# A change to a kernel

A Trainium2 kernel in raw Bass. Each change is traced through the code before it is run; then its result is given, and at the end why.

## The inputs

From the reference program:

~~~python
D_MODEL = 2048
BATCH = 1
SEQ = 256
DEPTH = 1
MIX_WIDTH = D_MODEL
ATT_HEAD_DIM = 128
ATT_WIDTH = MIX_WIDTH // 2
ATT_HEADS = ATT_WIDTH // ATT_HEAD_DIM
MOBA_BLOCK = 256
MOBA_TOPK = 3
Q_BLOCK = 128
REL_BUCKETS = 32
REL_MAX_DIST = 128
SSM_WIDTH = MIX_WIDTH - ATT_WIDTH
SSM_HEAD_DIM = 64
SSM_HEADS = SSM_WIDTH // SSM_HEAD_DIM
SSM_GROUPS = 2
SSM_STATE = 128
SSM_CONV = 4
SSD_CHUNK = 128
CONV_CH = SSM_WIDTH + 2 * SSM_GROUPS * SSM_STATE
IN_PROJ = 3 * ATT_WIDTH + SSM_WIDTH + CONV_CH + SSM_HEADS
PEER_HEADS = 8
PEER_NKEYS = 128
PEER_EXPERTS = PEER_NKEYS * PEER_NKEYS
PEER_QDIM = 256
PEER_TOPK = 16
PEER_TOKEN_BLOCK = 128
EPS = 1e-6
kernel_name = 'hybrid_moba_ssd_peer_layer'
_drawn_inputs = setup_inputs
def setup_inputs(seed: int = 0) -> dict:
    key = jax.random.key(seed)
    ks = jax.random.split(key, 18)
    f32 = jnp.float32
    def nrm(k, shape, sc):
        return jax.random.normal(k, shape, f32) * sc
    x = nrm(ks[0], (BATCH, SEQ, D_MODEL), 1.0)
    attn_norm = 1.0 + nrm(ks[1], (DEPTH, D_MODEL), 0.02)
    w_in = nrm(ks[2], (DEPTH, D_MODEL, IN_PROJ), D_MODEL ** -0.5)
    conv_w = nrm(ks[3], (DEPTH, SSM_CONV, CONV_CH), SSM_CONV ** -0.5)
    conv_b = nrm(ks[4], (DEPTH, CONV_CH), 0.01)
    dt0 = jnp.exp(jax.random.uniform(ks[5], (DEPTH, SSM_HEADS), f32)
                  * (math.log(0.1) - math.log(1e-3)) + math.log(1e-3))
    dt_bias = dt0 + jnp.log(-jnp.expm1(-dt0))
    a_log = jnp.log(jax.random.uniform(ks[6], (DEPTH, SSM_HEADS), f32, 1.0, 16.0))
    d_skip = 1.0 + nrm(ks[7], (DEPTH, SSM_HEADS), 0.1)
    rel_bias = nrm(ks[8], (REL_BUCKETS, ATT_HEADS), 0.5)
    attn_out_norm = 1.0 + nrm(ks[9], (DEPTH, ATT_WIDTH), 0.02)
    ssm_out_norm = 1.0 + nrm(ks[10], (DEPTH, SSM_WIDTH), 0.02)
    w_out = nrm(ks[11], (DEPTH, MIX_WIDTH, D_MODEL), MIX_WIDTH ** -0.5)
    ffn_norm = 1.0 + nrm(ks[12], (DEPTH, D_MODEL), 0.02)
    peer_wq = nrm(ks[13], (DEPTH, D_MODEL, PEER_HEADS * PEER_QDIM), D_MODEL ** -0.5)
    peer_subkeys = nrm(ks[14], (DEPTH, PEER_HEADS, 2, PEER_NKEYS, PEER_QDIM // 2), (PEER_QDIM // 2) ** -0.5)
    peer_u = nrm(ks[15], (DEPTH, PEER_EXPERTS, D_MODEL), D_MODEL ** -0.5)
    peer_v = nrm(ks[16], (DEPTH, PEER_EXPERTS, D_MODEL), PEER_HEADS ** -0.5)
    final_norm = 1.0 + nrm(ks[17], (D_MODEL,), 0.02)
    return {'x': x, 'attn_norm': attn_norm, 'w_in': w_in, 'conv_w': conv_w, 'conv_b': conv_b,
            'dt_bias': dt_bias, 'a_log': a_log, 'd_skip': d_skip, 'rel_bias': rel_bias,
            'attn_out_norm': attn_out_norm, 'ssm_out_norm': ssm_out_norm, 'w_out': w_out,
            'ffn_norm': ffn_norm, 'peer_wq': peer_wq, 'peer_subkeys': peer_subkeys,
            'peer_u': peer_u, 'peer_v': peer_v, 'final_norm': final_norm}
def setup_inputs(seed=0):
    import zlib
    import numpy as np
    out = dict(_drawn_inputs(seed))
    spreads = {}
    factors = {'conv_b': 4.391,
     'attn_out_norm': 10.166,
     'ssm_out_norm': 10.099,
     'ffn_norm': 10.088,
     'final_norm': 7.943}
    for name, (base, spread) in spreads.items():
        noise = np.random.default_rng([zlib.crc32(name.encode()), seed]).standard_normal(out[name].shape)
        drawn = base * np.exp(spread * noise) if base else spread * noise
        out[name] = __import__('jax').numpy.asarray(drawn.astype(out[name].dtype))
    for name, factor in factors.items():
        out[name] = (out[name] * factor).astype(out[name].dtype)
    return out
~~~

## The kernel

This version passes the check below. Parts that the changes do not touch are left out, as marked.

~~~python
from contextlib import ExitStack
import numpy as np
import concourse.bass as bass
from concourse import mybir
ALU = mybir.AluOpType
ACT = mybir.ActivationFunctionType
AX_X = mybir.AxisListType.X
F32 = mybir.dt.float32
F32R = mybir.dt.float32r
U32 = mybir.dt.uint32
I32 = mybir.dt.int32
P = 128
D = 2048
T = 256
TH = T // P
NC = D // P
# ... lines 17 to 19 left out
SSM_HEADS = 16
# ... lines 21 to 24 left out
KEYS = 128
PH = 8
TOP = 16
# ... lines 28 to 30 left out
IN_TILES = 44
STAGES = {"in": IN_TILES, "out": NC, "q": NC, "u": KEYS, "v": KEYS}
PIECES = 4
PCOLS = NC * P // 2
XT, PROJ, CONVT, MIX, SCR = 0, 4096, 15360, 18432, 22528
# ... lines 36 to 41 stand in the diff
BIAS_UP = SEG
VN, SC0, SC1, PT = XN, XW, MIX, PROJ
MHI, MLO = PROJ, PROJ + 4096
X1T, SQ1, X1G = MIX, SCR, SCR + 4096
QT, SCORES, SUBK, X1 = PROJ, PROJ + 4096, XT, SCR
SCORES2, TOPV, TOPI, TOPIF, CAND, CAND2 = 12288, 12416, 12928, 13440, 13952, 18048
ONEHOT, PICKV, POS, POSF, KEEP = 2048, 27136, 27392, 27648, 28160
G1, G2, GMIX, CONVW, CONVB, DTB, ALOG, DSK = 0, 16, 32, 48, 96, 108, 124, 140
# ... lines 50 to 64 left out
def layer(nc, x_t, w_in, w_dt, w_out, w_q, subkeys, u_tab, v_tab, smalls_in, rel_bias,
          selectors, final_gain, out):
    scratch_bias = nc.dram_tensor("scratch_bias", (HEADS, T + P - 1), F32, kind="Internal").ap()
    scratch_x1 = nc.dram_tensor("scratch_x1", (P, TH * D), F32, kind="Internal").ap()
    scratch_h = nc.dram_tensor("scratch_h", (KEYS, P, T), F32, kind="Internal").ap()
    stage_src = {"in": w_in, "out": w_out, "q": w_q, "u": u_tab, "v": v_tab}
    base, at = {}, 0
    for name, slabs in STAGES.items():
        base[name] = at
        at += 2 * slabs
    ctx = ExitStack()
    with ctx:
        def sb(name, shape, dt=F32):
            return ctx.enter_context(nc.sbuf_tensor(name, shape, dt))
        def sem(name):
            return ctx.enter_context(nc.semaphore(name))
        arena = sb("arena", [P, ARENA])
# ... lines 82 to 87 stand in the diff
        w_hi = sb("w_hi", [P, 2, PCOLS], F32R)
# ... lines 89 to 99 stand in the diff
        ps = ctx.enter_context(nc.psum_tensor("ps", [P, 8, 512], F32))
        h_in = hot1[:, 0:4, :].rearrange("p (a b) k -> p a (b k)", a=2)
        act_f = hot2[:, 0:4, :].rearrange("p (a b) k -> p a (b k)", a=2)
        def cols(a, n, m=None):
            v = arena[:, a:a + n]
            return v if m is None else v.rearrange("p (a b) -> p a b", b=m)
        xt, xg = cols(XT, 4096, T), cols(XG, 4096, T)
# ... lines 107 to 109 left out
        x1t, sq1 = cols(X1T, 4096, T), cols(SQ1, 4096, T)
# ... lines 111 to 113 left out
        x_hi_f, x_lo_f, m_hi_f = (v[:, :, :].bitcast(F32) for v in (x_hi, x_lo, m_hi))
        flat = ps[:, :, :].rearrange("p b n -> p (b n)")
        A, B, C = 1024, 2048, 3072
        x_landed = [sem(f"x_landed{n}") for n in range(4)]
        smalls_landed = sem("smalls_landed")
        wdt_landed = sem("wdt_landed")
# ... lines 120 to 131 left out
        evacuated = sem("evacuated")
        pool_chain = sem("pool_chain")
        consts_ready = sem("consts_ready")
        xg_ready = sem("xg_ready")
        sq_ready = sem("sq_ready")
# ... lines 137 to 140 left out
        factor_ready = sem("factor_ready")
        x_hi_ready = sem("x_hi_ready")
        x_lo_ready = sem("x_lo_ready")
# ... lines 144 to 150 left out
        qk_ready = sem("qk_ready")
        negmax_ready = sem("negmax_ready")
        exp_ready = sem("exp_ready")
        probs_ready = sem("probs_ready")
        pt_ready = sem("pt_ready")
# ... lines 156 to 163 stand in the diff
        cs_ready = sem("cs_ready")
        conv_step = sem("conv_step")
        conv_ready = sem("conv_ready")
        silu_ready = sem("silu_ready")
        skip_ready = sem("skip_ready")
# ... lines 169 to 181 left out
        grown = sem("grown")
        m_ready = sem("m_ready")
        y_ready = sem("y_ready")
        y_added = sem("y_added")
        zsilu_ready = sem("zsilu_ready")
# ... lines 187 to 192 stand in the diff
        gate_sub = sem("gate_sub")
        gate_exp = sem("gate_exp")
        picks_ready = sem("picks_ready")
        picks_t_ready = sem("picks_t_ready")
        route_ready = sem("route_ready")
        scaled = sem("scaled")
        gelu_done = sem("gelu_done")
        h_stored = sem("h_stored")
        hot1_ready = sem("hot1_ready")
        hot2_ready = sem("hot2_ready")
        weighed = sem("weighed")
        gates_ready = sem("gates_ready")
        gates_copied = sem("gates_copied")
        h_landed = [sem(f"h_landed{n}") for n in range(2)]
        acted = sem("acted")
        a_hi_ready = sem("a_hi_ready")
# ... lines 209 to 217 left out
        def linker(eng, chain):
            n = [0]
            def chained(ins):
                n[0] += 1
                ins.then_inc(chain, 1)
            def settle():
                eng.wait_ge(chain, n[0])
            def link(ins):
                chained(ins)
                settle()
            return link, chained, settle
        def pairs(eng, pair, first, end):
# ... lines 230 to 232 left out
            if end - first > 1:
                with eng.Fori(first, end) as i:
# ... lines 235 to 238 left out
        @block.sync
        def _(sp):
            def load(src, slab, u):
                sp.dma_start(raw[:, u, :], src[slab, :, (u % 2) * PCOLS:(u % 2 + 1) * PCOLS]) \
# ... lines 243 to 249 stand in the diff
                    break
                with sp.Fori(1 if name == "in" else 0, slabs // 2) as i:
# ... lines 252 to 266 stand in the diff
            def load_h(n, a):
                sp.dma_start(h_in[:, a, :], scratch_h[n]).then_inc(h_landed[a], 16)
            for u in range(PIECES):
# ... lines 270 to 277 stand in the diff
                load_h(a, a)
            with sp.Fori(1, KEYS // 2) as i:
                for u in range(PIECES):
                    sp.wait_ge(lo_ready, i * PIECES + (base["v"] + u - PIECES + 1))
                    load(v_tab, i * 2 + u // 2, u)
                    if u % 2:
                        sp.wait_ge(acted, i * 2 + (u // 2 - 1))
                        load_h(i * 2 + u // 2, u // 2)
            for th in range(TH):
                sp.wait_ge(final_ready, th + 1)
                sp.dma_start(out[th * P:(th + 1) * P, :], cols(8192 + th * D, D)).then_inc(stored, 16)
            sp.wait_ge(stored, 16 * TH)
        @block.gpsimd
        def _(pool):
            link, _, _ = linker(pool, pool_chain)
            pool.memset(ones, 1.0).then_inc(consts_ready, 1)
            link(pool.memset(ident[:, :], 0.0))
            pool.affine_select(out=ident[:, :], in_=ident[:, :], compare_op=ALU.not_equal, fill=1.0,
                               base=0, pattern=[[-1, P]], channel_multiplier=1).then_inc(consts_ready, 1)
            link(pool.memset(tri, 1.0))
            pool.affine_select(out=tri, in_=tri, compare_op=ALU.is_ge, fill=0.0,
                               base=0, pattern=[[1, P]], channel_multiplier=-1).then_inc(consts_ready, 1)
            link(pool.memset(future, 0.0))
            pool.affine_select(out=future, in_=future, compare_op=ALU.is_ge, fill=-BIG,
                               base=0, pattern=[[1, P]], channel_multiplier=-1).then_inc(consts_ready, 1)
            link(pool.iota(hot1[:, 0, :].bitcast(I32), pattern=[[1, P]], base=0, channel_multiplier=0))
            pool.tensor_copy(iota_f[:, :], hot1[:, 0, :].bitcast(I32)).then_inc(consts_ready, 1)
            link(pool.memset(flip, 0.0))
            pool.affine_select(out=flip, in_=flip, compare_op=ALU.not_equal, fill=1.0,
                               base=1 - P, pattern=[[1, P]], channel_multiplier=1).then_inc(consts_ready, 1)
# ... lines 308 to 310 left out
            toeplitz = bass.AP(tensor=scratch_bias.tensor, offset=0,
# ... lines 312 to 315 left out
            pool.tensor_tensor(cols(XW, 1024, HD), cols(XN, 1024, HD),
                               dts[:, 4, 0:16].unsqueeze(2).broadcast_to([P, 16, HD]), ALU.mult) \
                .then_inc(xw_ready, 1)
            pool.wait_ge(ssq_ready, 1)
# ... lines 320 to 325 stand in the diff
            pool.dma_start(scratch_x1, cols(X1, TH * D)).then_inc(x1_saved, 16)
            def weigh(g, ready):
                pool.wait_ge(hot2_ready, ready)
                pool.tensor_tensor(hot2[:, :, :], hot2[:, :, :],
                                   route[:, 2, :].rearrange("p (g k) -> p g k", k=8)[:, g, :]
                                   .unsqueeze(2).broadcast_to([P, 8, KEYS]), ALU.mult).then_inc(weighed, 1)
            weigh(0, 1)
            with pool.Fori(1, NG) as g:
# ... lines 334 to 336 left out
            pool.dma_start(cols(0, TH * D), scratch_x1).then_inc(tail_landed, 16)
            pool.dma_start(cols(TH * D, D), final_gain.partition_broadcast(P)).then_inc(tail_landed, 16)
        @block.scalar
        def _(act):
            def hi(b, i, u):
                act.wait_ge(raw_landed[u], i * 16 + 16 * (b // PIECES + 1))
                if not (isinstance(i, int) and b + i * PIECES + u < 2):
                    act.wait_ge(w_hi_used, i * PIECES + (b + u - 1))
                    act.wait_ge(lo_ready, i * PIECES + (b + u - 1))
                act.activation(w_hi[:, u % 2, :], raw[:, u, :], ACT.Copy).then_inc(hi_ready, 1)
            def root(k, v, r):
                act.wait_ge(mean_ready, k + 1)
                act.activation(r, v, ACT.Ln).then_inc(ln_ready, 1)
                act.wait_ge(ln_ready, k + 1)
                act.activation(r, r, ACT.Exp, scale=-0.5).then_inc(root_ready, 1)
            act.dma_start(smalls[:, :], smalls_in).then_inc(smalls_landed, 16)
            act.dma_start(cols(WDT, 256), w_dt).then_inc(wdt_landed, 16)
# ... lines 354 to 376 stand in the diff
                    n = (p - 18) // 2
                    act.wait_ge(bias_flipped, n + 1)
                    act.activation(cols(BIAS + n * 1024, 1024), flat[:, C:C + 1024], ACT.Copy).then_inc(bias_copied, 1)
                if p == 22:
# ... lines 381 to 386 left out
                if p in (26, 27):
                    n = p - 26
                    act.wait_ge(xs_t_ready, n + 1)
                    act.activation(cols(XN + n * 1024, 1024), flat[:, (A, B)[n]:(A, B)[n] + 1024], ACT.Copy) \
                       .then_inc(xs_copied, 1)
                if p == 32:
                    act.wait_ge(bc_ready, 1)
                    act.activation(cols(BN, 256), flat[:, C:C + 256], ACT.Copy).then_inc(bc_copied, 1)
                    act.activation(cols(CB, 512), flat[:, C + 512:C + 1024], ACT.Copy).then_inc(bc_copied, 1)
                if p == 36:
                    act.wait_ge(state_ready, 1)
                    act.activation(cols(PREV, 1024), flat[:, B:B + 1024], ACT.Copy).then_inc(state_copied, 1)
                n, at = (p - SSD_AT) // SSD_STEP, (p - SSD_AT) % SSD_STEP
                if n in (2, 3) and at == 3:
# ... lines 401 to 403 left out
                    act.activation(cols(CE, 1024), flat[:, A:A + 1024], ACT.Exp).then_inc(grow_ready, 1)
# ... lines 405 to 423 left out
                if p in (ATT_AT + 1, ATT_AT + 2):
# ... lines 425 to 428 left out
                    act.activation(cols(CONVT + n * 1024, 1024), flat[:, (A, B)[n]:(A, B)[n] + 1024], ACT.Square) \
                       .then_inc(sq_ready, 1)
                if p == ATT_AT + 3:
                    act.wait_ge(evacuated, Z0 + 4)
                    act.activation(proj[:, Z0:Z0 + 4, :], proj[:, Z0:Z0 + 4, :], ACT.Silu).then_inc(zsilu_ready, 1)
            def square_y(g):
                act.wait_ge(gated_y, g + 1)
                dst = cols(CONVT + (2048 if g == 0 else 0), 1024)
                if g == 1:
                    act.wait_ge(ssq_ready, 2)
                act.activation(dst, cols(MIX + 2048 + g * 1024, 1024), ACT.Square).then_inc(sq_ready, 1)
            def m_upper(c0, c1, k):
                act.wait_ge(normed, k)
                act.activation(m_hi[:, c0:c1, :], mix[:, c0:c1, :], ACT.Copy).then_inc(m_hi_ready, 1)
# ... lines 443 to 447 left out
            act.wait_ge(evacuated, IN_TILES)
# ... lines 449 to 455 left out
            def take_x1(s, ring):
                act.wait_ge(x1g_ready, s + 1)
                act.activation(x_hi[:, s, :], cols(X1G + ring * T, T), ACT.Copy).then_inc(x_hi_ready, 1)
                act.activation(sq1[:, s, :], x1t[:, s, :], ACT.Square).then_inc(sq_ready, 1)
            def out_pair(i):
                for u in range(PIECES):
                    if isinstance(i, int) and i == 0 and u < 2:
                        continue
                    hi(b, i, u)
                    if isinstance(i, int) and i == 0 and u == 3:
                        take_x1(0, 0)
                    elif u % 2 and not (isinstance(i, int) and i == 0):
                        take_x1(i * 2 + (u // 2 - 1), (u // 2 + 1) % 2)
            pairs(act, out_pair, 0, NC // 2)
            b = base["q"]
            for u in range(2):
                hi(b, 0, u)
            take_x1(NC - 1, 1)
            root(4, cols(CAND, T), factor2)
            for u in range(2, PIECES):
                hi(b, 0, u)
            def plain_pair(i):
                for u in range(PIECES):
                    hi(b, i, u)
# ... lines 480 to 488 stand in the diff
                if u % 2 == 0 and not (isinstance(i, int) and i == 0):
                    gelu(i * 2 + (u // 2 - 2), u // 2)
            for p in range(16):
                u_piece(p // PIECES, p % PIECES)
                if 5 <= p < 13:
                    n = p - 5
                    dst = (SCORES if n < 4 else X1) + n % 4 * 1024
                    act.wait_ge(side_ready, n + 1)
                    act.activation(cols(dst, 1024), flat[:, (A, B, C)[n % 3]:(A, B, C)[n % 3] + 1024], ACT.Copy) \
# ... lines 498 to 502 left out
            for u in range(PIECES):
# ... lines 504 to 507 left out
                if u == 3:
                    act.wait_ge(picks_t_ready, 1)
                    act.activation(route[:, :, :], flat[:, A:A + 768].rearrange("p (a b) -> p a b", b=T),
                                   ACT.Copy).then_inc(route_ready, 1)
            u_pair(GATES_AT)
            act.wait_ge(x1_saved, 16)
            with act.Fori(GATES_AT + 1, GATES_AT + 1 + NG) as i:
                for u in range(PIECES):
                    u_piece(i, u)
                    if u == 2:
                        act.wait_ge(gates_ready, i - GATES_AT)
                        act.activation(G_by_token[:, i - (GATES_AT + 1), :, :],
                                       flat[:, A:A + 1024].rearrange("p (k i) -> p k i", i=KEYS), ACT.Copy) \
                           .then_inc(gates_copied, 1)
            pairs(act, u_pair, GATES_AT + 1 + NG, KEYS // 2)
            b = base["v"]
            def v_pair(i):
                for u in range(PIECES):
                    hi(b, i, u)
                    if u % 2 == 0:
                        act.wait_ge(acted, i * 2 + (u // 2 + 1))
                        act.wait_ge(w_used, i * PIECES + (b + u - 2))
                        act.activation(x_hi[:, u // 2, :], act_f[:, u // 2, :], ACT.Copy).then_inc(a_hi_ready, 1)
            for n in range(2):
                hi(b, 0, n)
                gelu(KEYS - 2 + n, n)
            for n in range(2):
                act.wait_ge(acted, n + 1)
                act.wait_ge(w_used, b)
                act.activation(x_hi[:, n, :], act_f[:, n, :], ACT.Copy).then_inc(a_hi_ready, 1)
            hi(b, 0, 2)
            hi(b, 0, 3)
            pairs(act, v_pair, 1, KEYS // 2)
            for th in range(TH):
                act.wait_ge(final_y, th + 1)
                act.activation(cols(16384 + th * D, D), cols(8192 + th * D, D), ACT.Square,
                               accum_out=dts[:, 2, th:th + 1]).then_inc(final_sq, 1)
            act.wait_ge(final_mean, 1)
            act.activation(dts[:, 1, 0:TH], dts[:, 3, 0:TH], ACT.Ln).then_inc(final_ln, 1)
            act.wait_ge(final_ln, 1)
            act.activation(dts[:, 1, 0:TH], dts[:, 1, 0:TH], ACT.Exp, scale=-0.5).then_inc(final_root, 1)
        @block.tensor
        def _(pe):
            def ssq(need, tiles, dst):
                pe.wait_ge(sq_ready, need)
                for c, tile in enumerate(tiles):
                    last = pe.matmul(dst, ones, tile, start=(c == 0), stop=(c == len(tiles) - 1))
                last.then_inc(ssq_ready, 1)
            def piece(b, i, u, xh, xl):
                first = isinstance(i, int) and b == 0 and i == 0
                if u % 2 == 0 and not first:
                    pe.wait_ge(evacuated, i * 2 + (b // 2 + u // 2 - 1))
                pe.wait_ge(hi_ready, i * PIECES + (b + u + 1))
                dst = ps[:, u // 2, 0:T]
# ... lines 562 to 568 left out
                for c in range(NC // 2):
                    last = pe.matmul(dst, w_lo[:, u % 2, c * P:(c + 1) * P], xh[:, c0 + c, :],
                                     start=False, stop=(c0 + c == NC - 1))
                last.then_inc(w_used, 1)
            b = base["in"]
            def in_piece(p):
                piece(b, p // PIECES, p % PIECES, x_hi, x_lo)
            def in_to(p0, p1):
                while p0 < p1 and p0 % PIECES:
                    in_piece(p0)
                    p0 += 1
                whole = (p1 - p0) // PIECES
                if whole > 0:
                    def one(i):
                        for u in range(PIECES):
                            piece(b, i, u, x_hi, x_lo)
                    pairs(pe, one, p0 // PIECES, p0 // PIECES + whole)
                    p0 += whole * PIECES
                for p in range(p0, p1):
                    in_piece(p)
            pe.wait_ge(consts_ready, 6)
            pe.wait_ge(x_lo_ready, 2)
            in_piece(0)
            pe.wait_ge(x_lo_ready, 4)
            in_piece(1)
            ssq(4, [mix[:, c, :] for c in range(NC)], flat[:, A:A + T])
            pe.wait_ge(bias_row, 1)
# ... lines 596 to 616 stand in the diff
              .then_inc(cs_ready, 1)
            pe.wait_ge(bias_landed, 16)
            for n in range(2):
                if n:
                    in_to(16, 19)
# ... lines 622 to 626 left out
            in_to(19, 25)
# ... lines 628 to 630 left out
            for ch in range(2):
                for j in range(8):
                    last = pe.transpose(flat[:, (A, B)[ch] + j * P:(A, B)[ch] + (j + 1) * P],
                                        convt[:, j, ch * P:(ch + 1) * P], ident[:, :])
# ... lines 635 to 664 left out
            def outputs(n):
# ... lines 666 to 672 left out
                for r in range(8):
                    head = g * 8 + r
                    rows = slice((r % 2) * HD, (r % 2 + 1) * HD)
                    dst = ps[rows, 6 + n % 2, (r // 2) * P:(r // 2 + 1) * P]
# ... lines 677 to 705 left out
            pe.wait_ge(evacuated, V0)
# ... lines 707 to 717 left out
            pe.wait_ge(evacuated, Z0)
# ... lines 719 to 727 left out
            for n in range(24):
# ... lines 729 to 733 left out
                last = pe.transpose(flat[:, A + n * P:A + (n + 1) * P], src, ident[:, :])
                if n % 8 == 7:
                    last.then_inc(pt_ready, 1)
            in_to(PT_AT + 1, ATT_AT + 1)
# ... lines 738 to 740 left out
            for h in range(HEADS):
                pe.matmul(flat[:, A + h * T:A + h * T + P], vn[:, h, :], pt[:, h, :], start=True, stop=True)
                for sc in range(TH):
                    last = pe.matmul(flat[:, A + h * T + P:A + (h + 1) * T], vn[:, sc * 8 + h, :],
# ... lines 745 to 747 left out
            in_to(ATT_AT + 1, 2 * IN_TILES)
            ssq(6, [convt[:, c, :] for c in range(8)], flat[:, C:C + T])
            ssq(7, [convt[:, 8 + c, :] for c in range(4)], flat[:, C + 512:C + 512 + T])
            ssq(8, [convt[:, c, :] for c in range(4)], flat[:, B:B + T])
            b = base["out"]
            pe.wait_ge(m_lo_ready, 1)
            piece(b, 0, 0, m_hi, m_lo)
            pe.wait_ge(m_lo_ready, 3)
            for u in range(1, PIECES):
                piece(b, 0, u, m_hi, m_lo)
            def out_pair(i):
# ... lines 759 to 765 stand in the diff
                for u in range(PIECES):
                    piece(b, i, u, x_hi, x_lo)
            pairs(pe, x_pair, 0, NC // 2)
            b = base["u"]
            for p in range(12):
                piece(b, p // PIECES, p % PIECES, x_hi, x_lo)
                if p >= 4:
                    n = p - 4
                    bank = (A, B, C)[n % 3]
                    if n == 0:
                        pe.wait_ge(evacuated, IN_TILES + 2 * NC)
# ... lines 777 to 779 left out
                    th, c0 = n % 4 // 2, n % 2 * 8
                    for c in range(8):
                        dst = flat[:, bank + c * P:bank + (c + 1) * P]
                        if n < 4:
                            last = pe.matmul(dst, qt[:, c0 + c, th * P:(th + 1) * P],
                                             cols(SUBK, 2048, P)[:, c0 + c, :], start=True, stop=True)
                        else:
                            last = pe.transpose(dst, x1t[:, c0 + c, th * P:(th + 1) * P], ident[:, :])
# ... lines 788 to 816 left out
            pe.wait_ge(evacuated, IN_TILES + 2 * NC + KEYS)
            pe.wait_ge(gates_copied, NG)
            def second(i, u, start, stop):
# ... lines 820 to 830 left out
                products(x_lo, w_hi, False, False).then_inc(w_hi_used, 1)
                pe.wait_ge(lo_ready, i * PIECES + (b + u + 1))
                products(x_hi, w_lo, False, stop).then_inc(w_used, 1)
            for u in range(PIECES):
                second(0, u, u < 2, False)
            with pe.Fori(1, KEYS // 2 - 1) as i:
                for u in range(PIECES):
                    second(i, u, False, False)
            for u in range(PIECES):
                second(KEYS // 2 - 1, u, False, u >= 2)
        @block.vector
        def _(dve):
            link, chained, settle = linker(dve, dve_chain)
            def mean(sums, features, v):
                dve.tensor_scalar(v, sums, 1.0 / features, EPS, ALU.mult, ALU.add).then_inc(mean_ready, 1)
            def newton(k, v, r, t):
                dve.wait_ge(root_ready, k + 1)
                link(dve.tensor_tensor(t, r, r, ALU.mult))
                link(dve.tensor_tensor(t, t, v, ALU.mult))
                link(dve.tensor_scalar(t, t, -0.5, 1.5, ALU.mult, ALU.add))
                dve.tensor_tensor(r, r, t, ALU.mult).then_inc(factor_ready, 1)
                dve.wait_ge(factor_ready, k + 1)
            def lo(b, i, u):
                dve.wait_ge(hi_ready, i * PIECES + (b + u + 1))
                if not (isinstance(i, int) and b + i * PIECES + u < 2):
                    dve.wait_ge(w_used, i * PIECES + (b + u - 1))
                dve.tensor_tensor(w_lo[:, u % 2, :], raw[:, u, :], w_hi[:, u % 2, :].bitcast(F32),
                                  ALU.subtract).then_inc(lo_ready, 1)
# ... lines 859 to 877 stand in the diff
            dve.wait_ge(ssq_ready, 1)
            mean(flat[:, A:A + T], D, cols(CE, T))
            lo(b, 0, 2)
            newton(0, cols(CE, T), f0, cols(CE + T, T))
            dve.wait_ge(bias_row, 2)
            dve.tensor_copy(cols(BROW, T + P - 1)[0:HEADS, :], ps[0:HEADS, 3, 0:T + P - 1]) \
               .then_inc(bias_staged, 1)
            both = lambda a: smalls[:, a:a + 16].unsqueeze(1).broadcast_to([P, 2, 16])
            two = lambda k: dts[:, k, :].rearrange("p (a b) -> p a b", b=16)
# ... lines 887 to 890 left out
            def project(s):
                slab_done(s)
                dve.tensor_tensor(proj[:, s, :], ps[:, s % 2, 0:T], f0, ALU.mult).then_inc(evacuated, 1)
            def convolve(j):
                dve.wait_ge(evacuated, j + 1)
                w = lambda k: smalls[:, CONVW + j * CONV + k:CONVW + j * CONV + k + 1]
                dve.tensor_scalar(convt[:, j, :], proj[:, XBC0 + j, :], w(CONV - 1),
                                  smalls[:, CONVB + j:CONVB + j + 1], ALU.mult, ALU.add).then_inc(conv_step, 1)
# ... lines 899 to 904 left out
            def ssd(n, at):
# ... lines 906 to 915 left out
                if at == 3:
                    dve.wait_ge(csb_read, n + 1)
                    dve.tensor_tensor(seg, seg, future.unsqueeze(1).broadcast_to([P, 8, P]), ALU.add) \
                       .then_inc(seg_ready, 1)
                if at == 5 and ch == 1:
                    dve.wait_ge(grow_ready, n - 1)
                    dve.tensor_tensor(ce, ce, convt[:, 10 + g, tok].unsqueeze(1).broadcast_to([P, 8, P]),
                                      ALU.mult).then_inc(grown, 1)
                if at == 6:
                    dve.wait_ge(decay_ready, n + 1)
                    dve.wait_ge(bc_copied, 2)
                    link(dve.tensor_tensor(seg, seg, cols(CB + n * P, P).unsqueeze(1).broadcast_to([P, 8, P]),
                                           ALU.mult))
                if at == 7:
                    if n:
                        dve.wait_ge(y_ready, n)
                    dve.tensor_tensor(mt, seg, dts[:, 0, heads].unsqueeze(2).broadcast_to([P, 8, P]), ALU.mult) \
                       .then_inc(m_ready, 1)
                if at == 9:
                    dve.wait_ge(y_ready, n + 1)
                    dve.wait_ge(skip_ready, 1)
                    y = mix[:, 8 + g * 4:12 + g * 4, tok]
                    dve.tensor_tensor(y, ps[:, 6 + n % 2, :].rearrange("p (a b) -> p a b", b=P), y, ALU.add) \
# ... lines 939 to 961 stand in the diff
                    link(dve.tensor_scalar(dts[:, 7, :], dts[:, 3, :], -1.0, None, ALU.add))
# ... lines 963 to 969 stand in the diff
                                                  op0=ALU.max, op1=ALU.add))
                    link(dve.tensor_scalar(dts[:, 6, 0:16], dts[:, 6, 0:16], -1.0, None, ALU.mult))
                    dve.tensor_tensor(two(5), two(0), dts[:, 6, 0:16].unsqueeze(1).broadcast_to([P, 2, 16]),
                                      ALU.mult).then_inc(da_ready, 1)
                if p == 20:
                    dve.wait_ge(cs_ready, 1)
                    link(dve.tensor_copy(dts[:, 1, :], flat[:, B + 64:B + 96]))
                    dve.tensor_tensor(dts[:, 4, 0:16], flat[:, B + 96:B + 112], dts[:, 1, 0:16], ALU.subtract) \
                       .then_inc(dt_step, 1)
                if p == 24:
                    dve.wait_ge(dt_act, 4)
                    dve.tensor_tensor(dts[:, 4, 0:16], dts[:, 4, 0:16], dts[:, 0, 0:16], ALU.mult) \
# ... lines 982 to 984 left out
                if p in (SCORES_AT + 2, SCORES_AT + 3):
# ... lines 986 to 988 left out
                    link(dve.scalar_tensor_tensor(
                        out=s1[:, h0:h0 + 4, :],
                        in0=flat[:, A + h0 * T:A + (h0 + 4) * T].rearrange("p (a b) -> p a b", b=T),
                        scalar=scale, in1=bias[:, h0:h0 + 4, :], op0=ALU.mult, op1=ALU.add))
# ... lines 993 to 999 left out
                if p == SCORES_AT + 7:
                    link(dve.tensor_reduce(dts[:, 2, 0:8], s0, AX_X, ALU.max))
                    dve.tensor_scalar(dts[:, 2, 0:16], dts[:, 2, 0:16], -1.0, None, ALU.mult).then_inc(negmax_ready, 1)
# ... lines 1003 to 1006 left out
                if p in (PROBS_AT + 1, PROBS_AT + 2):
                    h0 = 4 * (p - PROBS_AT - 1)
                    ins = dve.tensor_tensor(s1[:, h0:h0 + 4, :], s1[:, h0:h0 + 4, :],
                                            dts[:, 3, 8 + h0:12 + h0].unsqueeze(2).broadcast_to([P, 4, T]), ALU.mult)
                    if h0:
                        ins.then_inc(probs_ready, 1)
            def gate_y(g):
                dve.wait_ge(zsilu_ready, g + 1)
                y = mix[:, 8 + 4 * g:12 + 4 * g, :]
                dve.tensor_tensor(y, y, proj[:, Z0 + 4 * g:Z0 + 4 * g + 4, :], ALU.mult).then_inc(gated_y, 1)
            def norm(k, c0, c1):
# ... lines 1018 to 1020 left out
                for c in range(c0, c1):
                    ins = dve.scalar_tensor_tensor(out=mix[:, c, :], in0=mix[:, c, :],
                                                   scalar=smalls[:, GMIX + c:GMIX + c + 1], in1=r,
                                                   op0=ALU.mult, op1=ALU.mult)
                ins.then_inc(normed, 1)
# ... lines 1026 to 1037 left out
            dve.wait_ge(sq_ready, 7)
# ... lines 1039 to 1049 left out
            def add_x(s, ring):
                dve.wait_ge(w_used, s * 2 + (base["out"] + 2))
                dve.tensor_tensor(x1t[:, s, :], ps[:, ring, 0:T], xt[:, s, :], ALU.add).then_inc(evacuated, 1)
                dve.wait_ge(evacuated, s + (IN_TILES + 1))
                dve.tensor_scalar(cols(X1G + ring * T, T), x1t[:, s, :], gain2(s), None, ALU.mult) \
                   .then_inc(x1g_ready, 1)
            def lower_x(s, ring):
                dve.wait_ge(x_hi_ready, s + 5)
                dve.tensor_tensor(x_lo[:, s, :], cols(X1G + ring * T, T), x_hi_f[:, s, :], ALU.subtract) \
                   .then_inc(x_lo_ready, 1)
# ... lines 1060 to 1078 left out
            def take_q(s, bank):
                dve.wait_ge(w_used, s * 2 + (base["q"] + 2))
                dve.tensor_tensor(qt[:, s, :], ps[:, bank, 0:T], factor2, ALU.mult).then_inc(evacuated, 1)
# ... lines 1082 to 1090 left out
            def scale_u(s, bank):
                dve.wait_ge(w_used, s * 2 + (base["u"] + 2))
                dve.tensor_tensor(ps[:, bank, 0:T], ps[:, bank, 0:T], factor2, ALU.mult).then_inc(scaled, 1)
# ... lines 1094 to 1134 left out
            half = [P, PH // 2, TOP, TOP]
# ... lines 1136 to 1188 left out
            dve.tensor_tensor(cols(KEEP + 2 * TH * P, 256, TOP), pick,
                              cols(POSF, 16).unsqueeze(2).broadcast_to([P, 16, TOP]), ALU.mult).then_inc(picks_ready, 1)
            next_piece()
            next_piece()
            def hot_rows(dst, a, g, signal):
                dve.tensor_tensor(dst[:, :, :], iota_f[:, :].unsqueeze(1).broadcast_to([P, 8, KEYS]),
                                  route[:, a, :].rearrange("p (g k) -> p g k", k=8)[:, g, :]
                                  .unsqueeze(2).broadcast_to([P, 8, KEYS]), ALU.is_equal).then_inc(signal, 1)
# ... lines 1197 to 1216 left out
            def gate(n, a, landed):
                dve.wait_ge(h_landed[a], landed)
                dve.tensor_tensor(act_f[:, a, :], h_in[:, a, :], G[:, n, :], ALU.mult).then_inc(acted, 1)
            def lower_a(a, ready):
                dve.wait_ge(acted, ready)
                dve.wait_ge(a_hi_ready, ready)
                dve.tensor_tensor(x_lo[:, a, :], act_f[:, a, :], x_hi_f[:, a, :], ALU.subtract).then_inc(a_lo_ready, 1)
# ... lines 1224 to 1242 left out
            dve.wait_ge(w_used, b + 2 * KEYS)
# ... lines 1244 to 1247 left out
            dve.wait_ge(final_sq, TH)
            dve.tensor_scalar(dts[:, 3, 0:TH], dts[:, 2, 0:TH], 1.0 / D, EPS, ALU.mult, ALU.add).then_inc(final_mean, 1)
# ... lines 1250 to 1255 left out
            for th in range(TH):
                y = cols(8192 + th * D, D)
                dve.scalar_tensor_tensor(out=y, in0=y, scalar=dts[:, 1, th:th + 1], in1=cols(TH * D, D),
                                         op0=ALU.mult, op1=ALU.mult).then_inc(final_ready, 1)
def slabs_of(w, tiles):
    return np.ascontiguousarray(w.reshape(NC, P, tiles, P).transpose(2, 1, 0, 3)).reshape(tiles, P, NC * P)
def kernel(**inputs):
# ... lines 1263 to 1265 left out
    w_in = a["w_in"][0]
# ... lines 1267 to 1269 left out
    smalls = np.concatenate([
# ... lines 1271 to 1302 left out
~~~

## The check

Each version is built for the chip and then run in the instruction-level simulator with its race detector on. The run must end, and the outputs must be finite and agree with the reference within bounds. A version can fail by a data race, a semaphore race, a deadlock, NaN or inf, wrong values, a read of memory that it has not written, or a refusal by the build. The simulator fills memory that was never written with NaN and refuses most reads of bytes that still belong to an earlier tile.

## Change 1, to the kernel above

~~~diff
--- before.py
+++ after.py
@@ -36,6 +36,7 @@
 ARENA = KEYS * T
 XG = PROJ + 28 * T
 WDT, RELB, SEL, BROW = SCR, SCR + 256, SCR + 512, SCR + 1024
+WDTHI, WDTLO, DTF = SCR + 1408, SCR + 1664, SCR
 XN, BN, XW, PREV = SCR, SCR + 2048, SCR + 2304, SCR + 3328
 SEG, MT, CE, CB, BIAS = SCR + 4352, SCR + 5376, SCR + 6400, SCR + 7424, SCR + 7936
 FACTOR0 = SCR + 9984
@@ -82,6 +83,8 @@
         arena_at = nc.sbuf_base - 4 * ARENA
         m_hi = nc.alloc_sbuf_tensor_at("m_hi", [P, NC, T], F32R, offset=arena_at + 4 * MHI)
         m_lo = nc.alloc_sbuf_tensor_at("m_lo", [P, NC, T], F32R, offset=arena_at + 4 * MLO)
+        wdt_hi = nc.alloc_sbuf_tensor_at("wdt_hi", [P, NC, SSM_HEADS], F32R, offset=arena_at + 4 * WDTHI)
+        wdt_lo = nc.alloc_sbuf_tensor_at("wdt_lo", [P, NC, SSM_HEADS], F32R, offset=arena_at + 4 * WDTLO)
         x_hi = sb("x_hi", [P, NC, T], F32R)
         x_lo = sb("x_lo", [P, NC, T], F32R)
         raw = sb("raw", [P, PIECES, PCOLS])
@@ -89,11 +92,12 @@
         w_lo = sb("w_lo", [P, 2, PCOLS], F32R)
         aux = sb("aux", [P, 512])
         tri, future, flip, ones = (aux[:, n * P:(n + 1) * P] for n in range(4))
-        gelu_out, factor2 = aux[:, 0:T], aux[:, T:2 * T]
+        factor2 = aux[:, T:2 * T]
         ident = sb("ident", [P, P])
         iota_f = sb("iota_f", [P, P])
         smalls = sb("smalls", [P, SMALLS])
         dts = sb("dts", [P, 9, 32])
+        gelu_out = [aux[:, 0:T], dts[:, 0:8, :].rearrange("p a b -> p (a b)")]
         route = sb("route", [P, 3, T])
         hot1 = sb("hot1", [P, 8, KEYS])
         hot2 = sb("hot2", [P, 8, KEYS])
@@ -156,8 +160,11 @@
         pt_copied = sem("pt_copied")
         att_ready = sem("att_ready")
         att_copied = sem("att_copied")
+        wdt_hi_ready = sem("wdt_hi_ready")
+        wdt_lo_ready = sem("wdt_lo_ready")
         dtraw_ready = sem("dtraw_ready")
-        factor_t_ready = sem("factor_t_ready")
+        dt_scaled = sem("dt_scaled")
+        dt_t_ready = sem("dt_t_ready")
         dt_step = sem("dt_step")
         dt_act = sem("dt_act")
         da_ready = sem("da_ready")
@@ -187,6 +194,7 @@
         gated_y = sem("gated_y")
         x1_ready = sem("x1_ready")
         x1g_ready = sem("x1g_ready")
+        sq_added = sem("sq_added")
         side_ready = sem("side_ready")
         side_copied = sem("side_copied")
         x1_saved = sem("x1_saved")
@@ -243,7 +251,10 @@
                   .then_inc(raw_landed[u], 16)
             for n in range(4):
                 sp.dma_start(cols(XT + n * 1024, 1024), x_t[:, n * 1024:(n + 1) * 1024]).then_inc(x_landed[n], 16)
-                load(w_in, n // 2, n)
+                if n % 2:
+                    load(w_in, 0, n // 2)
+            for u in range(2, PIECES):
+                load(w_in, u // 2, u)
             for name, slabs in STAGES.items():
                 src = stage_src[name]
                 if name in "uv":
@@ -252,15 +263,15 @@
                     for u in range(PIECES):
                         sp.wait_ge(lo_ready, i * PIECES + (base[name] + u - PIECES + 1))
                         load(src, i * 2 + u // 2, u)
-            def store_h(s):
+            def store_h(s, a):
                 sp.wait_ge(evacuated, s + (IN_TILES + 2 * NC + 1))
-                sp.dma_start(scratch_h[s], gelu_out).then_inc(h_stored, 16)
+                sp.dma_start(scratch_h[s], gelu_out[a]).then_inc(h_stored, 16)
             def u_pair(i):
                 for u in range(PIECES):
                     sp.wait_ge(lo_ready, i * PIECES + (base["u"] + u - PIECES + 1))
                     load(u_tab, i * 2 + u // 2, u)
                     if u % 2 and not (isinstance(i, int) and i * 2 + u // 2 < 3):
-                        store_h(i * 2 + (u // 2 - 3))
+                        store_h(i * 2 + (u // 2 - 3), (u // 2 + 1) % 2)
             u_pair(0)
             u_pair(1)
             pairs(sp, u_pair, 2, KEYS // 2)
@@ -270,8 +281,8 @@
                 sp.wait_ge(lo_ready, base["v"] + u - PIECES + 1)
                 load(v_tab, u // 2, u)
                 if u % 2:
-                    store_h(KEYS - 3 + u // 2)
-            store_h(KEYS - 1)
+                    store_h(KEYS - 3 + u // 2, (u // 2 + 1) % 2)
+            store_h(KEYS - 1, 1)
             sp.wait_ge(h_stored, 16 * KEYS)
             sp.wait_ge(gates_ready, NG)
             for a in range(2):
@@ -320,6 +331,13 @@
             pool.tensor_tensor(mix[:, 8:16, :], convt[:, 0:8, :],
                                smalls[:, DSK:DSK + 8].unsqueeze(2).broadcast_to([P, 8, T]), ALU.mult) \
                 .then_inc(skip_ready, 1)
+            def add_sq(s):
+                pool.wait_ge(sq_ready, s + 9)
+                pool.tensor_tensor(sq1[:, 0, :], sq1[:, 0, :], sq1[:, s, :], ALU.add).then_inc(sq_added, 1)
+            add_sq(1)
+            with pool.Fori(2, NC - 1) as s:
+                pool.wait_ge(sq_added, s - 1)
+                add_sq(s)
             pool.wait_ge(evacuated, IN_TILES + NC)
             pool.dma_start(cols(SUBK, 2048), subkeys).then_inc(sub_landed, 16)
             pool.wait_ge(side_copied, 8)
@@ -354,23 +372,25 @@
             act.dma_start(cols(RELB, 8)[0:BUCKETS, :], rel_bias).then_inc(bias_in_landed, 16)
             act.dma_start(cols(SEL, T + P - 1)[0:BUCKETS + 1, :], selectors).then_inc(bias_in_landed, 16)
             b = base["in"]
-            for n in range(2):
-                hi(b, 0, n)
             for n in range(4):
                 act.wait_ge(xg_ready, n + 1)
                 act.activation(x_hi[:, 4 * n:4 * n + 4, :], xg[:, 4 * n:4 * n + 4, :], ACT.Copy) \
                    .then_inc(x_hi_ready, 1)
+                if n % 2:
+                    hi(b, 0, n // 2)
+            act.wait_ge(wdt_landed, 16)
+            act.activation(wdt_hi[:, :, :], cols(WDT, 256, SSM_HEADS), ACT.Copy).then_inc(wdt_hi_ready, 1)
             for n in range(4):
                 act.activation(cols(MIX + n * 1024, 1024), cols(XT + n * 1024, 1024), ACT.Square) \
                    .then_inc(sq_ready, 1)
             root(0, cols(CE, T), cols(FACTOR0, T))
             for p in range(2, 2 * IN_TILES):
                 hi(b, p // PIECES, p % PIECES)
-                if p == 6:
+                if p == 8:
                     act.wait_ge(dt_step, 1)
                     act.activation(dts[:, 2, :], dts[:, 1, :], ACT.Exp, scale=-1.0).then_inc(dt_act, 1)
                     act.activation(dts[:, 6, 0:16], smalls[:, ALOG:ALOG + 16], ACT.Exp).then_inc(dt_act, 1)
-                if p == 8:
+                if p == 10:
                     act.wait_ge(dt_step, 2)
                     act.activation(dts[:, 4, :], dts[:, 3, :], ACT.Ln).then_inc(dt_act, 1)
                 if p in (18, 20):
@@ -480,9 +500,9 @@
             pairs(act, plain_pair, 1, NC // 2)
             def gelu(s, bank):
                 act.wait_ge(scaled, s + 1)
-                if not (isinstance(s, int) and s == 0):
-                    act.wait_ge(h_stored, s * 16)
-                act.activation(gelu_out, ps[:, bank, 0:T], ACT.Gelu).then_inc(evacuated, 1)
+                if not (isinstance(s, int) and s < 2):
+                    act.wait_ge(h_stored, (s - 1) * 16)
+                act.activation(gelu_out[bank], ps[:, bank, 0:T], ACT.Gelu).then_inc(evacuated, 1)
             b = base["u"]
             def u_piece(i, u):
                 hi(b, i, u)
@@ -596,21 +616,19 @@
             pe.matmul(ps[0:HEADS, 3, 0:T + P - 1], cols(RELB, 8)[0:BUCKETS + 1, :],
                       cols(SEL, T + P - 1)[0:BUCKETS + 1, :], start=True, stop=True).then_inc(bias_row, 1)
             in_to(2, 4)
-            pe.wait_ge(wdt_landed, 16)
-            wdt = cols(WDT, 256, 16)
+            pe.wait_ge(wdt_lo_ready, 1)
+            for c in range(NC):
+                for w, x in ((wdt_hi, x_hi), (wdt_hi, x_lo), (wdt_lo, x_hi)):
+                    last = pe.matmul(ps[0:SSM_HEADS, 4, 0:T], w[:, c, :], x[:, c, :],
+                                     start=(c == 0 and x is x_hi and w is wdt_hi), stop=(c == NC - 1 and w is wdt_lo))
+            last.then_inc(dtraw_ready, 1)
+            in_to(4, 6)
+            pe.wait_ge(dt_scaled, 1)
             for th in range(TH):
-                dst = flat[:, B + th * 16:B + th * 16 + 16]
-                for c in range(NC):
-                    for n, half in enumerate((x_hi_f, x_lo_f)):
-                        last = pe.matmul(dst, half[:, c, th * P:(th + 1) * P], wdt[:, c, :],
-                                         start=(c == 0 and n == 0), stop=(c == NC - 1 and n == 1))
-            last.then_inc(dtraw_ready, 1)
-            pe.wait_ge(factor_ready, 1)
-            for th in range(TH):
-                last = pe.transpose(flat[:, B + 512 + th * P:B + 512 + (th + 1) * P],
-                                    cols(FACTOR0 + th * P, P), ident[:, :])
-            last.then_inc(factor_t_ready, 1)
-            in_to(4, 16)
+                last = pe.transpose(flat[:, B + 512 + th * 16:B + 528 + th * 16],
+                                    cols(DTF + th * P, P)[0:SSM_HEADS, :], ident[0:SSM_HEADS, 0:SSM_HEADS])
+            last.then_inc(dt_t_ready, 1)
+            in_to(6, 16)
             pe.wait_ge(da_ready, 1)
             pe.matmul(flat[:, B + 64:B + 96], tri, dts[:, 5, :], start=True, stop=True)
             pe.matmul(flat[:, B + 96:B + 112], ones, dts[:, 5, 0:16], start=True, stop=True) \
@@ -759,7 +777,8 @@
                 for u in range(PIECES):
                     piece(b, i, u, m_hi, m_lo)
             pairs(pe, out_pair, 1, NC // 2)
-            ssq(8 + NC, [sq1[:, c, :] for c in range(NC)], flat[:, A:A + T])
+            pe.wait_ge(sq_added, NC - 2)
+            ssq(8 + NC, [sq1[:, c, :] for c in (0, NC - 1)], flat[:, A:A + T])
             pe.wait_ge(x_lo_ready, 4 + NC)
             b = base["q"]
             def x_pair(i):
@@ -859,19 +878,22 @@
             def slab_done(slab):
                 dve.wait_ge(w_used, slab * 2 + 2)
             dve.wait_ge(smalls_landed, 16)
-            for n in range(4):
-                dve.wait_ge(x_landed[n], 16)
-                for c in range(4 * n, 4 * n + 4):
-                    ins = dve.tensor_scalar(xg[:, c, :], xt[:, c, :], smalls[:, G1 + c:G1 + c + 1], None, ALU.mult)
-                ins.then_inc(xg_ready, 1)
+            b = base["in"]
+            for half in range(2):
+                for n in (2 * half, 2 * half + 1):
+                    dve.wait_ge(x_landed[n], 16)
+                    for c in range(4 * n, 4 * n + 4):
+                        ins = dve.tensor_scalar(xg[:, c, :], xt[:, c, :], smalls[:, G1 + c:G1 + c + 1], None, ALU.mult)
+                    ins.then_inc(xg_ready, 1)
+                for n in (2 * half, 2 * half + 1):
+                    dve.wait_ge(x_hi_ready, n + 1)
+                    dve.tensor_tensor(x_lo[:, 4 * n:4 * n + 4, :], xg[:, 4 * n:4 * n + 4, :],
+                                      x_hi_f[:, 4 * n:4 * n + 4, :], ALU.subtract).then_inc(x_lo_ready, 1)
+                lo(b, 0, half)
+            dve.wait_ge(wdt_hi_ready, 1)
+            dve.tensor_tensor(wdt_lo[:, :, :], cols(WDT, 256, SSM_HEADS), wdt_hi[:, :, :].bitcast(F32), ALU.subtract) \
+               .then_inc(wdt_lo_ready, 1)
             dve.memset(cols(RELB, 8)[BUCKETS:BUCKETS + 1, :], -BIG)
-            b = base["in"]
-            for n in range(4):
-                dve.wait_ge(x_hi_ready, n + 1)
-                dve.tensor_tensor(x_lo[:, 4 * n:4 * n + 4, :], xg[:, 4 * n:4 * n + 4, :],
-                                  x_hi_f[:, 4 * n:4 * n + 4, :], ALU.subtract).then_inc(x_lo_ready, 1)
-                if n < 2:
-                    lo(b, 0, n)
             dve.wait_ge(bias_in_landed, 32)
             dve.memset(cols(BROW, T + P - 1), 0.0).then_inc(bias_row, 1)
             f0 = cols(FACTOR0, T)
@@ -939,23 +961,22 @@
                        .then_inc(y_added, 1)
             for p in range(3, 2 * IN_TILES):
                 lo(b, p // PIECES, p % PIECES)
+                if p == 4:
+                    dve.wait_ge(dtraw_ready, 1)
+                    dve.tensor_tensor(cols(DTF, T)[0:SSM_HEADS, :], ps[0:SSM_HEADS, 4, 0:T], f0[0:SSM_HEADS, :],
+                                      ALU.mult).then_inc(dt_scaled, 1)
                 if p % 2:
                     s = (p - 3) // 2
                     project(s)
                     if s < CONV_TILES:
                         convolve(s)
-                if p == 5:
-                    dve.wait_ge(dtraw_ready, 1)
-                    dve.wait_ge(factor_t_ready, 1)
-                    link(dve.tensor_copy(dts[:, 7, 0:1], flat[:, B + 512:B + 513]))
-                    link(dve.tensor_copy(dts[:, 7, 1:2], flat[:, B + 512 + P:B + 513 + P]))
-                    for th in range(TH):
-                        link(dve.tensor_scalar(dts[:, 0, th * 16:th * 16 + 16], flat[:, B + th * 16:B + th * 16 + 16],
-                                               dts[:, 7, th:th + 1], None, ALU.mult))
-                    link(dve.tensor_tensor(two(0), two(0), both(DTB), ALU.add))
+                if p == 7:
+                    dve.wait_ge(dt_t_ready, 1)
+                    link(dve.tensor_tensor(two(0), flat[:, B + 512:B + 544].rearrange("p (a b) -> p a b", b=16),
+                                           both(DTB), ALU.add))
                     link(dve.tensor_scalar(dts[:, 1, :], dts[:, 0, :], -1.0, None, ALU.mult))
                     dve.tensor_tensor(dts[:, 1, :], dts[:, 0, :], dts[:, 1, :], ALU.max).then_inc(dt_step, 1)
-                if p == 8:
+                if p == 9:
                     dve.wait_ge(dt_act, 2)
                     dve.tensor_scalar(dts[:, 3, :], dts[:, 2, :], 1.0, None, ALU.add).then_inc(dt_step, 1)
                     dve.wait_ge(dt_step, 2)
@@ -963,7 +984,7 @@
                     link(dve.tensor_tensor(dts[:, 7, :], dts[:, 2, :], dts[:, 7, :], ALU.subtract))
                     link(dve.reciprocal(dts[:, 8, :], dts[:, 3, :]))
                     link(dve.tensor_tensor(dts[:, 7, :], dts[:, 7, :], dts[:, 8, :], ALU.mult))
-                if p == 10:
+                if p == 11:
                     dve.wait_ge(dt_act, 3)
                     link(dve.tensor_tensor(dts[:, 7, :], dts[:, 7, :], dts[:, 4, :], ALU.add))
                     link(dve.scalar_tensor_tensor(out=dts[:, 0, :], in0=dts[:, 0, :], scalar=0.0, in1=dts[:, 7, :],
~~~

### Trace

1. The hunks, in order.
   - Constants: `WDTHI`, `WDTLO`, `DTF` inside the `SCR` region.
   - Tensors: `wdt_hi`, `wdt_lo` (F32R, [P,16,16]) laid over the arena.
   - `gelu_out` becomes two buffers, `aux[:, 0:T]` and `dts[:, 0:8, :]`.
   - Semaphores: `wdt_hi_ready`, `wdt_lo_ready`, `dt_scaled`, `dt_t_ready` and `sq_added` added; `factor_t_ready` removed.
   - SP: the order of the first weight loads; `store_h(s, a)` picks a buffer.
   - Pool: `add_sq` sums `sq1` slabs 1..14 into slab 0.
   - ACT: `hi` moved among the `x_hi` copies; `wdt_hi` made; dt activations at p 8 and 10; `gelu` waits one store less.
   - PE: dt product as [16, 256] in bank 4, transposes into bank 5, `in_to` split at 6, and a two-tile `ssq`.
   - DVE: start-up split in halves, `wdt_lo`, dt scaling at p 4, dt steps at 7, 9, 11.

2. Do the arena overlays collide? Relative to `SCR`: WDT 0–255, RELB 256–263, SEL 512–894, BROW 1024–1406, WDTHI 1408–1663, WDTLO 1664–1919. These are disjoint. `DTF` reuses 0–255. Its DVE write follows `dve.wait_ge(dtraw_ready, 1)`, and the PE reaches that only after `wdt_lo_ready`, which follows both reads of WDT. XN overwrites 0–2047 at p 26 and 27 after `xs_t_ready`, which the PE issues after the dt product and its transposes. Closed.

3. Can start-up stall? SP issues x0, x1, w piece 0, x2, x3, w piece 1, then pieces 2 and 3 as `load(w_in, u // 2, u)`: slab 1, both halves. DVE makes xg 0 and 1 (`xg_ready` 2). ACT makes x_hi 0 and 1, then `hi(b, 0, 0)`. DVE makes x_lo 0 and 1 and `lo(b, 0, 0)`, which needs `hi_ready` 1. The second half repeats this with `hi_ready` 2. ACT then needs only `wdt_landed`, and DVE `wdt_hi_ready`. There is no cycle.

4. Is the dt product right? The three terms are hi·hi, hi·lo and lo·hi. `start` is true only at c=0 with `wdt_hi` and `x_hi`; `stop` only at c=15 with `wdt_lo`. The output is 256 fp32 columns in bank 4, partitions 0–15. One group is open there, so no other `first_mm` can clear its bits. DVE multiplies by `f0[0:SSM_HEADS, :]`, which comes from the all-`ones` product and so is equal on every partition. The transposes give [128, 16] at bank 5 columns 0–15 and 16–31, and DVE reads them as [P,2,16]. Values and shapes match.

5. Does the dt pipeline deadlock?
   - DVE p=3: `project(0)` makes `evacuated` 1.
   - p=4: `lo` needs `w_used` 3, which pieces 0–2 give; then it needs `dtraw_ready`, which the PE issues after `in_to(2, 4)`.
   - PE pieces 4 and 5 need `evacuated` 1 and `lo_ready` 5 and 6; the latter come at DVE p=4 and p=5. `dt_scaled` is already sent at p=4, so the transposes run.
   - DVE p=7: `project(2)` needs `w_used` 6, then `dt_t_ready`, already issued after piece 5.
   - ACT p=8: `hi` precedes `act.wait_ge(dt_step, 1)`, which DVE gives at p=7 with only `hi_ready` 8 needed.
   - DVE p=9 needs `dt_act` 2, ACT p=10 needs `dt_step` 2, DVE p=11 needs `dt_act` 3. Each is produced earlier in pace.
   - The PE needs `da_ready` after piece 15. DVE gives it at p=11.
   
   `in_to(6, 16)` does 6 and 7, then pairs 2..3. Closed.

6. `add_sq`: the count before the out stage is 8. Slab s's square makes `sq_ready` s+9, so `s + 9` is right for in-order ACT increments. Slabs 1..14 give 14 increments. `pool.wait_ge(sq_added, s - 1)` serialises the running sum, s=2 waiting for 1 and s=14 for 13. The PE waits for 14 and for `sq_ready` 24, then adds slabs 0 and 15. GpSimd touches only SBUF here. Correct.

7. Is `dts` free as the second gelu buffer? Printed SSM and attention uses precede the u stage. The final uses come after all h loads, which SP issues after `sp.wait_ge(h_stored, 16 * KEYS)`. The routing between them is left out (lines 1094–1188), so a use of rows 0–7 there cannot be judged.

8. The two-buffer handshake. `store_h(s, a)` waits for `evacuated` of gelu s and issues a DMA with `.then_inc(h_stored, 16)`. Buffer parity: in `u_pair`, u=1 stores s=2i−3 (odd) with a=1 and u=3 stores s=2i−2 with a=0; the tail has 125→1, 126→0, 127→1. `gelu(i * 2 + (u // 2 - 2), u // 2)` gives the same parity. The indices agree.

9. Does `act.wait_ge(h_stored, (s - 1) * 16)` prove that store s−2 has left the buffer? Take s=2, which needs store 0 finished, count 16.
   - ACT issues gelu 0 with no wait, then gelu 1 with no wait.
   - SP store 0 starts after gelu 0. SP store 1 starts after gelu 1; between them SP waits only on `lo_ready` and `evacuated`, never on `h_stored`.
   - ACT reaches gelu 2 after gelu 1, so store 1 may be in flight beside store 0, both incrementing `h_stored`. By the count alone, 16 can be made of parts from both.

   The Trainium skill's DMA page states this case: engines finish independently, and with two DMAs in flight on one semaphore a multiple-of-16 wait can pass before the earlier has landed. The same page says completion is not FIFO per issuing engine.

10. Does another chain order store s−2 before store s−1? Middle trip s=50: store 49 needs gelu 49, which waited for 48·16, meant to cover stores 0..47. Store 48 is not included, so 48 and 49 can be in flight together, and gelu 50 waits for 49·16 to cover store 48. The last, s=127, waits 126·16 with stores 125 and 126 possibly open. The old form waited `s * 16` for a single buffer: gelu s could not run before store s−1 finished, so one store was in flight and the count was unambiguous. That property is lost. The overwritten buffer is then also exposed to a write during the DMA's read, but the root is the ambiguous wait.

11. Elsewhere, reused slots have a semaphore each (`raw_landed[u]`, `h_landed[a]`), and `sp.wait_ge(h_stored, 16 * KEYS)` counts every store, so it stays sound.

12. Weighing: the dt rewrite, the overlays and the partial sums close. The shared `h_stored` with two stores in flight does not, and it arises from the code on any schedule the detector considers. The unseen use of `dts` in routing is only a possibility. The forecast is a semaphore race on `h_stored`, with a data race on `gelu_out` as the alternative reading.

Verdict before the run: it fails with a semaphore race (chance of passing: 10 in 100).

### Result

The version failed with a semaphore race.

~~~text
SemaphoreRace: Activation (I-1433) waits for semaphore $193 h_stored >= 2016, which can be met by SP (I-285) (incremented it to 2016) and also by SP (I-291) (incremented it to 2032): on hardware the wait may pass after either.
~~~

## Trying a fix

Step 10 found it at s=127: `gelu` waits for 126·16 = 2016, reached by store 125 (I-285), while store 126 (I-291) takes `h_stored` to 2032 unordered. Each buffer needs its own semaphore: buffer `bank` has had (s - bank)/2 stores, giving count (s - bank) * 8.

~~~diff
--- before.py
+++ after.py
@@ -206,5 +206,5 @@
         scaled = sem("scaled")
         gelu_done = sem("gelu_done")
-        h_stored = sem("h_stored")
+        h_stored = [sem(f"h_stored{n}") for n in range(2)]
         hot1_ready = sem("hot1_ready")
         hot2_ready = sem("hot2_ready")
@@ -266,5 +266,5 @@
             def store_h(s, a):
                 sp.wait_ge(evacuated, s + (IN_TILES + 2 * NC + 1))
-                sp.dma_start(scratch_h[s], gelu_out[a]).then_inc(h_stored, 16)
+                sp.dma_start(scratch_h[s], gelu_out[a]).then_inc(h_stored[a], 16)
             def u_pair(i):
                 for u in range(PIECES):
@@ -284,5 +284,6 @@
                     store_h(KEYS - 3 + u // 2, (u // 2 + 1) % 2)
             store_h(KEYS - 1, 1)
-            sp.wait_ge(h_stored, 16 * KEYS)
+            for a in range(2):
+                sp.wait_ge(h_stored[a], 8 * KEYS)
             sp.wait_ge(gates_ready, NG)
             for a in range(2):
@@ -502,5 +503,5 @@
                 act.wait_ge(scaled, s + 1)
                 if not (isinstance(s, int) and s < 2):
-                    act.wait_ge(h_stored, (s - 1) * 16)
+                    act.wait_ge(h_stored[bank], (s - bank) * 8)
                 act.activation(gelu_out[bank], ps[:, bank, 0:T], ACT.Gelu).then_inc(evacuated, 1)
             b = base["u"]
~~~

Store s on a buffer follows gelu s, which now waits for every earlier store of that buffer, so no uncounted increment can meet the wait. Counts run from 16 at s=2 and 3 to 1008 at s=126 and 127, and SP ends with 1024 on each. One more semaphore is used. A left-out use of `h_stored`, or of `dts` during routing, could still fail, but neither is likely. Chance of passing: 85 in 100.

The patched version passed the check.

The run confirms separate completion counts and the bounds `(s - bank) * 8` and `8 * KEYS`; the patched version was not run on a chip. The patch cures the fault: only stores on different buffers can still overlap, so the two buffers and the rest of the change stay, and nothing is given up. The forecast's "neither is likely" about uses of `h_stored` or `dts` was a guess at left-out lines. "Each buffer needs its own semaphore" is stricter than the rule: one shared semaphore would also do if SP waited for each store to complete before it issued the next, but then the stores could not overlap.

## Why change 1 failed

By the detector's rule, an increment that the reported wait does not count must come after the wait or after the increments it counted. Before the change, Gelu s waited for all s earlier stores, and store s came after Gelu s, so one store was in flight. The Trainium skill's DMA page asks for one semaphore per in-flight slot. It reports stale data on trn2 from an early pass, so a chip could store wrong values.

The trace in hindsight. Step 9's count argument decided it for step 10's s=127 case, the wait reported, where no other chain orders the two stores. The message names the last wait, and why that one is named is not shown. Step 7 left open the use of `dts` as a buffer, because the routing lines are left out; the patched version keeps that buffer and passes, so within the simulator the doubt is settled. The dt pipeline of step 5 and the `add_sq` sums of step 6 also stand there unchanged.

To carry over. When one DMA buffer becomes two and the reuse wait is relaxed by one store, check that each buffer has its own completion semaphore, or that every increment a wait does not count is ordered after the wait or after the increments it counts. A total shared by two unordered stores does not say which one has finished.
